# A change to a kernel

A Trainium2 kernel in raw Bass. Each change is traced through the code before it is run; then its result is given, and at the end why.

## The inputs

From the reference program:

~~~python
D_MODEL = 1024
BATCH = 1
SEQ = 512
DEPTH = 2
N_MIXERS = 2
N_META = 16
N_HEADS = 8
HEAD_DIM = D_MODEL // (2 * N_HEADS)
V_DIM = 2 * HEAD_DIM
CONV_WIDTH = 3
CONV_GROUPS = 8
D_FF = 4 * D_MODEL
Q_BLOCK = 128
RMS_EPS = 1e-6
N_ATTN_LAYERS = (DEPTH + 1) // 2
N_CONV_LAYERS = DEPTH // 2
DEPTH_2 = 1
CHUNK = 64
D_MIX = D_MODEL
D_POOL = D_MIX // 2
POOL_WINDOWS = (2, 4, 8, 16)
N_POOL_GROUPS = len(POOL_WINDOWS)
POOL_GROUP = D_POOL // N_POOL_GROUPS
D_RWKV = D_MIX - D_POOL
RWKV_HEAD = 64
N_RWKV_HEADS = D_RWKV // RWKV_HEAD
DECAY_LORA = 64
AAA_LORA = 64
D_SHIFT = 3 * D_RWKV + DECAY_LORA + AAA_LORA
D_IN = 2 * D_POOL + D_SHIFT + D_RWKV
NORM_EPS = 1e-6
GN_EPS = 64e-5
_drawn_inputs = setup_inputs
def setup_inputs(seed=0):
    out = dict(first_inputs(seed))
    for name, value in second_inputs(seed + 1).items():
        if name != "x":
            out[name + "_2"] = value
    return out
def setup_inputs(seed=0):
    import zlib
    import numpy as np
    out = dict(_drawn_inputs(seed))
    spreads = {}
    factors = {'pool_scale_2': 7.931,
     'a0_2': 6.386,
     'k_k_2': 21.71,
     'k_a_2': 3.415,
     'gn_gain_2': 6.109,
     'gn_bias_2': 28.195}
    for name, (base, spread) in spreads.items():
        noise = np.random.default_rng([zlib.crc32(name.encode()), seed]).standard_normal(out[name].shape)
        drawn = base * np.exp(spread * noise) if base else spread * noise
        out[name] = __import__('jax').numpy.asarray(drawn.astype(out[name].dtype))
    for name, factor in factors.items():
        out[name] = (out[name] * factor).astype(out[name].dtype)
    return out
~~~

## The kernel

This version passes the check below. Parts that the changes do not touch are left out, as marked.

~~~python
from contextlib import ExitStack
import math
import numpy as np
import concourse.bass as bass
from concourse import mybir
F32 = mybir.dt.float32
F32R = mybir.dt.float32r
ACT = mybir.ActivationFunctionType
ALU = mybir.AluOpType
P = 128
D = 1024
KT = D // P
META, SEQ = 16, 512
TOK = META + SEQ
# ... lines 15 to 20 left out
ALL = (0, TOK)
NEED = (META - (CW - 1), TOK)
OUT = (META, TOK)
SPLIT = META + SEQ // 2
BANK = 512
# ... lines 26 to 31 left out
C_IDENT, C_ONES, C_DIST = 0, P, 2 * P
C_BLK = C_DIST + TOK
# ... lines 34 to 37 left out
HD = 64
# ... lines 39 to 50 left out
def where(cols):
    a, b = cols
    off = BANK - SPLIT
    return [(a, SPLIT, a + off, BANK), (SPLIT, b, BANK, b + off)], slice(a + off, b + off)
def part(cols, half=None):
    return where(cols)[0] if half is None else [where(cols)[0][half]]
def block_part(cols, half=None):
    if cols[1] - cols[0] > BANK:
        return part(cols, half)
    mid = BANK + SPLIT - cols[0]
    return [[(*cols, BANK, 2 * BANK)], [(cols[0], SPLIT, BANK, mid)], [(SPLIT, cols[1], mid, 2 * BANK)]][
        0 if half is None else half + 1]
def block_slice(cols):
    p = block_part(cols)
    return slice(p[0][2], p[-1][3])
def tokens(cols, half=None, off=0):
    p = part(cols, half)
    return slice(p[0][0] - off, p[-1][1] - off)
# ... lines 69 to 80 left out
def square_slot(k, half):
    q = k + KT * half
    return q % 2, TOK // 2 * (q // 2 % 2)
def held(cols, j, half):
    w = cols[1] - cols[0]
    first = SPLIT - cols[0]
    if half is None:
        return [(j, 0, 0, w)] if w <= BANK else [(j, 0, 0, first), ((6, 7, 4, 5)[j], 0, first, w)]
    if half == 0:
        return [(j, 0, 0, first)]
    return [(j, first, first, w)] if w <= BANK else [((6, 7, 4, 5)[j], 0, first, w)]
def program(nc, xT, vecs, consts, mats, weights, out):
    NBLK = weights.shape[0]
    with ExitStack() as whole:
        def sb(name, shape, dt=F32, ctx=whole):
            return ctx.enter_context(nc.sbuf_tensor(name, shape, dt))
        def sem(name):
            return whole.enter_context(nc.semaphore(name))
        hres = sb("hres", [P, KT, TOK])
        vec = sb("vec", [P, V_END])
        con = sb("con", [P, C_END])
        raw = sb("raw", [P, 2, D])
        whi = sb("whi", [P, 4, D], F32R)
        wlo = sb("wlo", [P, 4, D], F32R)
        sq = sb("sq", [P, 2, TOK])
        acc = sb("acc", [P, TOK])
        rms = sb("rms", [P, TOK])
        rstd = sb("rstd", [P, 2, TOK])
        t1 = sb("t1", [P, 2, TOK])
        eps_t = sb("eps_t", [P, 2])
        warm = sb("warm", [P, 1])
        mat = sb("mat", [P, 2 * SEQ])
        first = ExitStack()
        xh = sb("xh", [P, KT, TOK], F32R, first)
        xl = sb("xl", [P, KT, TOK], F32R, first)
        NW = NEED[1] - NEED[0]
# ... lines 117 to 123 stand in the diff
            prob = sb("prob", [P, 2, 2, TOK], F32, attn)
# ... lines 125 to 131 stand in the diff
            coef = sb("coef", [P, 40], F32, attn)
# ... lines 133 to 139 stand in the diff
            ah.append(sb("ah1", [P, KT, NW], F32R, mlp))
            al.append(sb("al1", [P, KT, NW], F32R, mlp))
# ... lines 142 to 147 stand in the diff
                return sb(name, [P, *(shape or (NCH, CH))], F32, tri)
            def chain_mats(i):
                return [[mats_of(f"{n}{i}{x}") for x in range(2)] for n in ("MR", "BKt", "UV")]
            DL = [mats_of(f"DL{x}") for x in range(2)]
            Dm, Ya, Yb, Zb = (mats_of(n) for n in ("Dm", "Ya", "Yb", "Zb"))
            PB2, PB4 = (mats_of(n, 2, 2, 4, CH) for n in ("PB2", "PB4"))
            first_mats = chain_mats(0)
            MR, BKt, UV = zip(first_mats, chain_mats(1))
        second = ExitStack()
        x2h = sb("x2h", [P, KT, SEQ], F32R, second)
        x2l = sb("x2l", [P, KT, SEQ], F32R, second)
        sg, av, cs, Gp, Gt, Gi, k2 = (sb(n, [P, SEQ], F32, second) for n in ("sg", "av", "cs", "Gp", "Gt", "Gi", "k2"))
        kn, tw = acc[:, 0:SEQ], con[0:HD, C_DIST:C_DIST + SEQ]
        z = sb("z", [P, 13, 1 + SEQ], F32, second)
        zu = sb("zu", [P, 4, PAD + SEQ], F32, second)
        gate = sb("gate", [P, 8, SEQ], F32, second)
        BK = sb("BK", [P, PAIRS, NCH, 2, CH], F32, second)
        bonus = sb("bonus", [P, PAIRS, SEQ], F32, second)
        g_end = sb("g_end", [P, PAIRS, NCH], F32, second)
        Sg = sb("Sg", [P, CH], F32, second)
        ET, B8 = (b.rearrange("p (c t) -> p c t", t=CH) for b in (k2[:], z[:, 0, 1:]))
        second.close()
        at_ = sq[:, 0, 0:SEQ].rearrange("p (c t) -> p c t", t=CH)
        Wm = rstd[:, 1, 0:SEQ].rearrange("p (c t) -> p c t", t=CH)
        gn_y, gn_sd, gn_c = acc[:, 0:SEQ], rms[:, 0:SEQ], rstd[:, 0, 0:SEQ]
        G = [whole.enter_context(nc.psum_tensor(f"G{i}", [P, 2 * BANK], F32)) for i in range(2)]
        ST = whole.enter_context(nc.psum_tensor("ST", [P, 2 * BANK], F32))
        PO = whole.enter_context(nc.psum_tensor("PO", [P, BANK], F32))
        PV = whole.enter_context(nc.psum_tensor("PV", [P, BANK], F32))
# ... lines 177 to 180 left out
        hi_ready = sem("hi_ready"); lo_ready = sem("lo_ready")
        block_done = sem("block_done"); tile_out = sem("tile_out")
# ... lines 183 to 196 left out
        v_turned = sem("v_turned"); v_copied = sem("v_copied")
# ... lines 198 to 203 left out
        def S(name):
            if name not in sems:
                sems[name] = sem(name)
            return sems[name]
        def bank(n):
            return (G[0][:, 0:BANK], G[0][:, BANK:], G[1][:, 0:BANK], G[1][:, BANK:], ST[:, 0:BANK], ST[:, BANK:],
# ... lines 210 to 214 left out
        HALF = [slice(0, 4), slice(4, 8)]
        ROW = [slice(0, HD), slice(HD, P)]
        B_IN2, B_O2 = 192, 217
        ident = con[:, C_IDENT:C_IDENT + P]
# ... lines 219 to 244 left out
        def queries(i):
            return (0, META) if i == 0 else (META + P * (i - 1), P)
        def keys(i):
            return [(0, META)] + [(META + P * j, P) for j in range(i)]
        def span(i):
            return META + P * i
        def score_start(i):
            return BANK - META if span(i) > BANK else BANK
# ... lines 253 to 258 left out
        def qkv_acc(s):
            return G[s % 2 if s < 3 else 0]
# ... lines 261 to 298 left out
        def alpha(p, x, c):
            return z[ROW[x], 1 + p, 1 + CH * c:1 + CH * c + CH]
        def rcv(p, x, c):
            return z[ROW[x], 5 + p, 1 + CH * c:1 + CH * c + CH]
# ... lines 303 to 306 left out
        def _(sp):
# ... lines 308 to 313 left out
            load_rows(0)
            load_rows(1)
            sp.dma_start(con[:, 0:C_BLK], consts[:, 0:C_BLK]).then_inc(con_loaded, 16)
            for k in range(2, 5):
                load_rows(k)
            load_first(1)
            for k in range(5, KT):
                load_rows(k)
            sp.dma_start(con[:, C_BLK:], consts[:, C_BLK:]).then_inc(con2_loaded, 16)
            sp.dma_start(mat[:], mats).then_inc(mat_loaded, 16)
            def load(b, j, s):
                if isinstance(b, int) and b < 2:
                    return
                sp.wait_ge(lo_ready, b - 1)
                src = weights[b] if isinstance(b, int) else weights[bass.ds(b, 1)].rearrange("b p n -> p (b n)")
                sp.dma_start(raw[:, s % 2], src).then_inc(w_loaded[s % 2], 16)
            blocks(sp, 0, NBLK, load)
            for k in range(KT):
                sp.wait_ge(S("out_ready"), k + 1)
                sp.dma_start(out[k * P:(k + 1) * P, :], hres[:, k, META:]).then_inc(stored, 16)
            sp.wait_ge(stored, 16 * KT)
        @block.gpsimd
        def _(pool):
            def low(b, j, s):
                pool.wait_ge(hi_ready, b + 1)
                if not isinstance(b, int) or b >= 4:
                    pool.wait_ge(block_done, b - 3)
                nc.gpsimd.tensor_tensor(wlo[:, s], raw[:, s % 2], whi[:, s].bitcast(F32), ALU.subtract)\
                    .then_inc(lo_ready, 1)
            done = 0
            for b in (B_MLP[0], B_CI, B_MLP[1], B_IN2):
                blocks(pool, done, b - done, low)
                done = b + HELD
            blocks(pool, done, B_O2 + 3 - done, low)
            pool.wait_ge(tile_out, B_IN2 + 17)
            pool.wait_ge(S("BK_ready"), 4 * PAIRS)
            pool.wait_ge(S("pads_set"), 3)
            pool.wait_ge(con2_loaded, 16)
            n = 0
            for g, w in enumerate(POOL_W):
                src = zu[:, g]
                for i in range(g + 1):
                    dst = t1[:, i % 2]
                    sh = 1 << i
                    if n:
                        pool.wait_ge(S("pool_step"), n)
                    nc.gpsimd.tensor_tensor(dst[:, PAD:], src[:, PAD:], src[:, PAD - sh:PAD + SEQ - sh], ALU.add)\
                        .then_inc(S("pool_step"), 1)
                    src = dst
                    n += 1
                mean = (Gt, Gi, cs, Gp)[g]
                fix = con[:, C_PFIX + 16 * g:C_PFIX + 16 * g + 16]
                pool.wait_ge(S("pool_step"), n)
                nc.gpsimd.tensor_tensor(src[:, PAD:PAD + 16], src[:, PAD:PAD + 16], fix, ALU.mult)\
                    .then_inc(S("pool_step"), 1)
                pool.wait_ge(S("pool_step"), n + 1)
                nc.gpsimd.tensor_scalar(mean[:], src[:, PAD:], 1.0 / w, None, ALU.mult).then_inc(S("pool_step"), 1)
                pool.wait_ge(S("pool_step"), n + 2)
# ... lines 372 to 375 left out
        def _(act):
            def split(b, s):
# ... lines 378 to 384 left out
            def step(b0, n, evac=None):
                def body(b, j, s):
                    if isinstance(b, int):
                        split(b + HELD, s)
# ... lines 389 to 406 left out
            def post_squares(b0, i, cols, layer, n):
                s = 2 * i + 2
                new = b0 + KT
                for j in range(KT - HELD):
                    split(b0 + j + HELD, j)
                    act.wait_ge(tile_out, b0 + j + 1)
# ... lines 413 to 416 left out
                def half_square_of(j, half):
                    c = tokens(cols, half, cols[0])
                    if half:
                        act.wait_ge(tile_out, b0 + j + 1)
# ... lines 421 to 426 left out
                def input_row(k, half):
                    if k < KT:
                        c = tokens(cols, half)
                        act.wait_ge(h_ready, 2 * KT * i + KT * half + k + 1)
                        hi = x2h[:, k, tokens(cols, half, META)] if layer == 2 else xh[:, k, c]
# ... lines 432 to 434 left out
                def input_square(k, half):
# ... lines 436 to 439 left out
                    nc.scalar.activation(t1[:, r, o:o + c.stop - c.start], hres[:, k, c], ACT.Square).then_inc(sq_ready, 1)
# ... lines 441 to 443 left out
                split(new, 0)
# ... lines 445 to 448 left out
                split(new + 1, 1)
# ... lines 450 to 452 left out
                split(new + 2, 2)
# ... lines 454 to 456 left out
                split(new + 3, 3)
# ... lines 458 to 465 left out
            def mlp(layer, cols, i, pre):
                b0 = B_MLP[layer]
                w = cols[1] - cols[0]
                for c in range(FF_CHUNKS + 1):
                    if c < FF_CHUNKS:
                        f = 5 * layer + c + 1
                        def up(b, j, s4):
                            act.wait_ge(tile_out, b + 1)
                            nc.scalar.activation(tile(ah[f % 2], j, slice(0, w)), t1[:, s4 % 2, 0:w], ACT.Square)\
                                .then_inc(a_hi, 1)
                            act.wait_ge(a_ready, j + (8 * f - 1))
                            nc.scalar.activation(act2[:, s4 % 2, 0:w], t1[:, s4 % 2, 0:w], ACT.Square)\
# ... lines 478 to 486 left out
            split(0, 0)
            for k in range(KT):
                act.wait_ge(h_loaded[k], 16)
                if k in (4, 6):
                    split(k // 2 - 1, k // 2 - 1)
# ... lines 492 to 499 left out
            def turned_weights(t):
                i = t % 5
                rows = queries(i)[1]
# ... lines 503 to 508 left out
                nc.scalar.activation(aT[0:META, t % 2, 0, 0:rows], mb[0:META, m0:m0 + rows], ACT.Copy).then_inc(at_copied, 1)
            def attended(t):
                h, i = divmod(t, 5)
                rows = queries(i)[1]
# ... lines 513 to 515 left out
                nc.scalar.activation(o_all[0:rows, h % 2, i, :], PV[0:rows, 0:P], ACT.Copy, scale=rden[0:rows, 0, t:t + 1])\
# ... lines 517 to 520 left out
                nc.scalar.activation(o_sq[0:rows, :], o_all[0:rows, h % 2, i, :], ACT.Square, accum_out=oss[0:rows, t:t + 1])\
                    .then_inc(oss_ready, 1)
            def exponentials(n):
                rows, w = queries(n % 5)[1], span(n % 5)
                for c in range(2):
# ... lines 526 to 528 left out
                    nc.scalar.activation(prob[0:rows, n % 2, c, 0:w], negs[0:rows, n % 2, c, 0:w], ACT.Exp, scale=-1.0,
                                         bias=nmax[0:rows, c, n:n + 1], accum_out=den[0:rows, c, n:n + 1])\
# ... lines 531 to 534 left out
            for s in range(TURNS):
                prev, cur = tiles(s - 1), tiles(s)
                if cur and s % 3 == 0:
                    h = s // 3 - 1
                    act.wait_ge(v_turned, h + 1)
                    if h >= 2:
                        act.wait_ge(o_ready, 5 * (h - 1))
                    nc.scalar.activation(vtok[:, h % 2, 1:5, :], G[1][:, BANK:].rearrange("p (j v) -> p j v", v=P), ACT.Copy)\
                        .then_inc(v_copied, 1)
                    nc.scalar.activation(vtok[0:META, h % 2, 0, :], G[1][0:META, 0:P], ACT.Copy).then_inc(v_copied, 1)
# ... lines 545 to 563 left out
                if s < 24:
                    split(s + 3, (s + 3) % 4)
# ... lines 566 to 570 left out
                if s % 3 == 2 and s < 24:
# ... lines 572 to 575 left out
                    nc.scalar.activation(biasT[:, h % 2], con[:, C_DIST:C_DIST + TOK], ACT.Copy, scale=slope)\
                        .then_inc(bias_ready, 1)
                if prev and prev[-1] % 5 == 4:
                    h = prev[-1] // 5
                    act.wait_ge(oss_ready, 5 * (h + 1))
                    hs = slice(5 * h, 5 * h + 5)
# ... lines 582 to 584 left out
            split(B_AO + 3, 3)
            post_squares(B_AO, 0, NEED, 0, 2)
            mlp(0, NEED, 1, (1, 0))
            for j in range(KT):
                for r in range(3):
                    b = B_CI + 3 * j + r
                    split(b + HELD, b % 4)
# ... lines 592 to 595 left out
            for j in range(25):
                split(B_IN2 + j + HELD, (B_IN2 + j) % 4)
                p, i = feature_step(j)
                if j == 1:
                    act.wait_ge(S("shifted"), 1)
                    nc.scalar.activation(tw[:], z[0:HD, 0, 1:], ACT.Tanh).then_inc(S("tanh_ready"), 1)
# ... lines 602 to 617 left out
                for n in {20: range(4), 21: (4,), 22: (5,), 23: (6,), 24: (7,)}.get(j, ()):
                    act.wait_ge(tile_out, B_IN2 + 18 + n)
# ... lines 620 to 623 left out
            def system(p, name, g):
                n2 = 2 * p + g + 1
                if name == "rv":
                    act.wait_ge(S("rv_turned"), p + 1)
                    for x in range(2):
                        nc.scalar.activation(UV[p % 2][x][ROW[1 - x]], chunks(bank(0))[ROW[1 - x]], ACT.Copy)\
# ... lines 630 to 650 left out
            def tail(p, name, c):
# ... lines 652 to 656 left out
                elif name == "sd":
                    act.wait_ge(S("var_ready"), p + 1)
                    nc.scalar.activation(gn_sd, bank(7), ACT.Sqrt, scale=1.0 / HD, bias=eps_t[:, 1:2])\
# ... lines 660 to 667 left out
            for steps in (STEPS, ENDS):
# ... lines 669 to 671 left out
                for kind, n, name, g in steps:
# ... lines 673 to 676 left out
                    elif kind == out_ and n % KT == KT - 1:
                        b = B_O2 + n // KT + 4
                        split(b, b % 4)
            last_high(KT - 1)
            for j in range(KT):
                act.wait_ge(tile_out, B_O2 + j + 1)
                if j >= 2:
                    act.wait_ge(psq_added, POST_ADD * 4 + j - 1)
                nc.scalar.activation(sq[:, j % 2, 0:SEQ], hres[:, j, META:], ACT.Square).then_inc(psq_ready, 1)
            stat_root(9, OUT)
        @block.vector
        def _(dve):
            def stat_recip(s, cols, half=None):
                c = tokens(cols, half)
                dve.wait_ge(rms_ready, stat_count(s, half))
                nc.vector.reciprocal(rstd[:, s % 2, c], rms[:, c]).then_inc(rstd_ready, 1)
            def low_x(f, layer, n, k, cols, half=None):
# ... lines 694 to 696 left out
                o = tokens(cols, half, META) if layer == 2 else c
# ... lines 698 to 707 left out
            def tile_to_m(j, acc_of, c, pos, before, count):
                mt = tile(m, j, c)
                if before is None:
                    nc.vector.tensor_copy(mt, acc_of[:, pos]).then_inc(count, 1)
                else:
                    dve.wait_ge(tile_out, j + (before + 1))
                    nc.vector.tensor_tensor(mt, acc_of[:, pos], mt, ALU.add).then_inc(count, 1)
            def out_tiles(b0, cols, before):
                def body(b, j, s):
                    dve.wait_ge(block_done, b + 1)
                    tile_to_m(j, G[s % 2], slice(0, cols[1] - cols[0]), block_slice(cols), before, tile_out)
# ... lines 719 to 723 left out
            def last_tiles(i, b0, cols, before, norm, pre):
                s = 2 * i + 1
                new = b0 + KT
                def half_tile(j, half):
# ... lines 728 to 732 left out
                    tile_to_m(j, bank(j - HELD), c, slice(0, c.stop - c.start), before, tile_out if half else half_out)
                def scaled(k, half):
                    o = tokens(cols, half, cols[0])
                    nc.vector.scalar_tensor_tensor(m[:, k, o], m[:, k, o], gain(*norm, k), rstd[:, s % 2, tokens(cols, half)],
# ... lines 737 to 749 left out
                for j in range(KT - HELD):
                    dve.wait_ge(block_done, b0 + j + 1)
                    tile_to_m(j, G[j % 2], slice(0, cols[1] - cols[0]), block_slice(cols), before, tile_out)
# ... lines 753 to 784 left out
            def held_tile(n, b, cols):
                if n < HELD:
                    return [(bank(g)[:, p0:p0 + o1 - o0], slice(o0, o1)) for g, p0, o0, o1 in held(cols, n, None)]
                return [(G[b % 2][:, block_slice(cols)], slice(0, cols[1] - cols[0]))]
            def mlp(layer, cols, s):
                b0 = B_MLP[layer]
                pos = block_slice(cols)
                w = cols[1] - cols[0]
                for c in range(FF_CHUNKS):
                    if c < FF_CHUNKS:
                        f = 5 * layer + c + 1
                        n0 = 32 * layer + 8 * c
                        def low(j, s4):
                            dve.wait_ge(a_hi, j + (8 * f + 1))
                            dve.wait_ge(sqr_ready, j + (n0 + 1))
                            nc.vector.tensor_tensor(tile(al[f % 2], j, slice(0, w)), act2[:, s4 % 2, 0:w],
                                                    tile(ah[f % 2], j, slice(0, w)).bitcast(F32), ALU.subtract)\
                                .then_inc(a_ready, 1)
                        def up(b, j, s4):
                            dve.wait_ge(block_done, b + 1)
                            if n0 or c or not isinstance(j, int) or j >= 2:
                                dve.wait_ge(sqr_ready, j + (n0 - 1))
                            pieces = [(G[s4 % 2][:, pos], slice(0, w))]
                            if c == 0:
                                pieces = held_tile(j, s4, cols)
                            for ps, o in pieces:
                                last = nc.vector.scalar_tensor_tensor(t1[:, s4 % 2, o], ps, 0.0,
                                                                      rstd[:, s % 2, cols[0] + o.start:cols[0] + o.stop],
                                                                      ALU.max, ALU.mult)
                            last.then_inc(tile_out, 1)
                            low(j, s4)
                        if c == 0:
                            for j in range(8):
                                up(b0 + UP[c] + j, j, (b0 + UP[c] + j) % 4)
                        else:
                            blocks(dve, b0 + UP[c], 8, up)
                    if 1 <= c < FF_CHUNKS:
                        out_tiles(b0 + DOWN[c - 1], cols, None if c == 1 else b0 + DOWN[c - 2])
# ... lines 823 to 828 stand in the diff
                nc.vector.tensor_tensor_reduce(lamt[:, a, :], lam[:, a, 0, :], lam[:, a, 1, :], 1.0, 0.0, ALU.mult,
                                               ALU.add, lamd[:, a:a + 1]).then_inc(lam_prod, 1)
            nc.vector.tensor_scalar(gsub[:], vec[:, V_SUBLN:V_SUBLN + 1], 1.0 - LAM_INIT, None, ALU.mult)\
                .then_inc(lam_ready, 1)
            for k in range(KT):
                low_x(0, 0, 0, k, ALL)
            stat_recip(0, ALL)
            dve.wait_ge(lam_exp, 1)
            nc.vector.tensor_scalar(lamd[:, 4:5], lamd[:, 3:4], lamd[:, 2:3], -LAM_INIT, ALU.subtract, ALU.add)\
                .then_inc(lam_ready, 1)
            dve.wait_ge(rstd_ready, 1)
            dve.wait_ge(lam_ready, 2)
            _, pos = where(ALL)
            def scale_heads(h):
                hs = slice(5 * h, 5 * h + 5)
                dve.wait_ge(orms_ready, h + 1)
                nc.vector.reciprocal(orstd[:, hs], orms[:, hs]).then_inc(orstd_ready, 1)
                dve.wait_ge(orstd_ready, h + 1)
                if h >= 2:
                    dve.wait_ge(ot_ready, h - 1)
                for i in range(5):
                    rows = queries(i)[1]
                    t = 5 * h + i
                    nc.vector.tensor_scalar(o_sc[0:rows, h % 2, i, :], o_all[0:rows, h % 2, i, :], orstd[0:rows, t:t + 1],
                                            None, ALU.mult).then_inc(osc_ready, 1)
            def differences(t):
                i = t % 5
                rows, w = queries(i)[1], span(i)
                dve.wait_ge(prob_ready, 2 * t + 2)
                nc.vector.reciprocal(rden[0:rows, :, t:t + 1], den[0:rows, :, t:t + 1]).then_inc(coef_step, 1)
                dve.wait_ge(coef_step, 2 * t + 1)
                nc.vector.scalar_tensor_tensor(coef[0:rows, t:t + 1], rden[0:rows, 1, t:t + 1], lamd[0:rows, 4:5],
                                               den[0:rows, 0, t:t + 1], ALU.mult, ALU.mult).then_inc(coef_step, 1)
                dve.wait_ge(coef_step, 2 * t + 2)
                nc.vector.scalar_tensor_tensor(prob[0:rows, t % 2, 1, 0:w], prob[0:rows, t % 2, 1, 0:w],
                                               coef[0:rows, t:t + 1], prob[0:rows, t % 2, 0, 0:w],
                                               ALU.mult, ALU.add).then_inc(a_done, 1)
            def head_low(h):
                dve.wait_ge(a_hi, h + 1)
                nc.vector.scalar_tensor_tensor(al[0][:, h, :], ST[:, where(NEED)[1]], gsub[:, 0:1],
                                               ah[0][:, h, :].bitcast(F32), ALU.mult, ALU.subtract).then_inc(a_ready, 1)
            for s in range(TURNS):
                cur = tiles(s)
                if s % 3 == 2 and turned_head(s) is not None:
                    head_low(turned_head(s))
                for n in cur:
                    h, i = divmod(n, 5)
                    q0, rows = queries(i)
                    w = span(i)
                    sh = META + P * 3 - q0
                    dve.wait_ge(bias_ready, h + 1)
                    for c in range(2):
                        dve.wait_ge(scores_ready, 2 * n + c + 1)
                        if n >= 2:
                            dve.wait_ge(prob_ready, 2 * n + c - 3)
                        nc.vector.tensor_tensor_reduce(negs[0:rows, n % 2, c, 0:w], (G[1], ST)[c][0:rows, score_start(i):score_start(i) + w],
                                                       biasT[0:rows, h % 2, sh:sh + w], -1.0, 3e38, ALU.add, ALU.min,
                                                       nmax[0:rows, c, n:n + 1]).then_inc(negs_ready, 1)
                if s % 3 == 1 and 0 <= (s - 7) // 3 < HEADS - 1:
                    scale_heads((s - 7) // 3)
                for t in cur[:1]:
                    differences(t)
# ... lines 891 to 898 stand in the diff
            head_low(HEADS - 1)
            last_tiles(0, B_AO, NEED, None, (0, 1), (0, 2))
            mlp(0, NEED, 2)
            last_tiles(1, B_MLP[0] + DOWN[3], NEED, B_MLP[0] + DOWN[2], (0, 3), (1, 0))
            for j in range(KT):
                for r in range(3):
                    b = B_CI + 3 * j + r
                    dve.wait_ge(block_done, b + 1)
                    if j >= 1 and r == 0:
                        dve.wait_ge(conv_step, 5 * j)
                    for ps, o in held_tile(3 * j + r, b, NEED):
                        last = nc.vector.scalar_tensor_tensor(cb[:, r, o], ps, 1.0,
                                                              rstd[:, 0, NEED[0] + o.start:NEED[0] + o.stop],
                                                              ALU.mult, ALU.mult)
                    last.then_inc(tile_out, 1)
                dve.wait_ge(tile_out, B_CI + 3 * j + 3)
                taps = [vec[:, V_CONV + CW * j + i:V_CONV + CW * j + i + 1] for i in range(CW)]
                nc.vector.tensor_tensor(cb[:, 2, :], cb[:, 2, :], cb[:, 1, :], ALU.mult).then_inc(conv_step, 1)
                dve.wait_ge(conv_step, 5 * j + 1)
                y = m[:, j, 2:2 + SEQ]
                nc.vector.tensor_scalar(y, cb[:, 2, 0:SEQ], taps[0], None, ALU.mult).then_inc(conv_step, 1)
                dve.wait_ge(conv_step, 5 * j + 2)
                for i in (1, 2):
                    nc.vector.scalar_tensor_tensor(y, cb[:, 2, i:i + SEQ], taps[i], y, ALU.mult, ALU.add)\
                        .then_inc(conv_step, 1)
                    dve.wait_ge(conv_step, 5 * j + 2 + i)
# ... lines 925 to 935 left out
            nc.vector.memset(t1[:, :, 0:PAD], 0.0).then_inc(S("pads_set"), 1)
            dve.wait_ge(S("pads_set"), 3)
            for j in range(25):
# ... lines 939 to 941 left out
                for ps, _ in held_tile(j, b, OUT):
                    nc.vector.scalar_tensor_tensor(dst, ps, 1.0, rstd[:, 0, META:], ALU.mult, ALU.mult).then_inc(tile_out, 1)
                if 1 <= j <= 13:
                    i = j - 1
                    zi = z[:, Z_SLOT[i]]
                    dve.wait_ge(tile_out, b)
                    if i >= 2:
                        dve.wait_ge(S("shifted"), i - 1)
                    nc.vector.tensor_tensor(t1[:, i % 2, PAD:], zi[:, 0:SEQ], zi[:, 1:], ALU.subtract)\
                        .then_inc(S("shift_step"), 1)
                    dve.wait_ge(S("shift_step"), i + 1)
                    nc.vector.scalar_tensor_tensor(zi[:, 1:], t1[:, i % 2, PAD:], col(V_MU, Z_SLOT[i]), zi[:, 1:], ALU.mult,
# ... lines 954 to 993 left out
                elif i == 4:
# ... lines 995 to 998 left out
                    for x in range(2):
                        r = ROW[x]
# ... lines 1001 to 1006 left out
            def system(p, name, k):
# ... lines 1008 to 1013 left out
                if name == "gram":
                    dve.wait_ge(S("gram_ready"), n2)
                    for x in range(2):
                        r = ROW[x]
# ... lines 1018 to 1028 left out
                elif name == "rv":
                    dve.wait_ge(S("gram_out"), 12 * (p + 1))
                    for x in range(2):
                        r = ROW[x]
                        eye = con[r, C_IDENT + HD * x:C_IDENT + HD * x + HD].unsqueeze(1).to_broadcast([HD, NCH, CH])
# ... lines 1034 to 1047 left out
            def tail(p, name, c):
                U = UV[p % 2]
                if name == "u":
                    if c == 0:
                        dve.wait_ge(S("q_out"), p + 1)
                        for x in range(2):
                            nc.vector.tensor_copy(U[x][ROW[x], 0, :], BK[ROW[x], p, 0, 0, :]).then_inc(S("u_out"), 1)
# ... lines 1055 to 1060 left out
                    for x in range(2):
                        nc.vector.tensor_tensor(U[x][ROW[x], c, :], bank(6)[ROW[x], 0:CH], BK[ROW[x], p, c, 0, :], ALU.add)\
# ... lines 1063 to 1073 left out
                elif name == "mu":
                    dve.wait_ge(S("yt_out"), p + 1)
                    dve.wait_ge(S("mu_ready"), p + 1)
                    nc.vector.scalar_tensor_tensor(gn_c, bank(7), -1.0 / HD, gn_y, ALU.mult, ALU.add)\
                        .then_inc(S("yc_ready"), 1)
                elif name == "norm":
                    if c < 4:
                        if c == 0:
                            dve.wait_ge(S("sd_ready"), p + 1)
                        q = slice(P * c, P * c + P)
# ... lines 1084 to 1119 left out
            for j in range(KT):
# ... lines 1121 to 1124 left out
                nc.vector.tensor_tensor(hres[:, j, META:], bank(j), hres[:, j, META:], ALU.add).then_inc(tile_out, 1)
# ... lines 1126 to 1129 left out
            for k in range(KT):
                nc.vector.scalar_tensor_tensor(hres[:, k, META:], hres[:, k, META:], col(V_FG, k), rstd[:, 1, META:], ALU.mult,
                                               ALU.mult).then_inc(S("out_ready"), 1)
        @block.tensor
        def _(pe):
            def stat_tile(s, k, cols, half=None):
# ... lines 1136 to 1138 left out
                for t0, t1_, p0, p1 in part(cols, half):
                    if s == 0:
                        squares = sq[:, k % 2, t0:t1_]
                    else:
                        r, o = square_slot(k, half)
                        squares = t1[:, r, o:o + t1_ - t0]
# ... lines 1145 to 1161 left out
            def some(to, w, ks, hi, lo, off, pieces):
                for k in ks:
                    ws = slice(k * P, k * P + P)
# ... lines 1165 to 1168 left out
            def begin(b):
                pe.wait_ge(lo_ready, b + 1)
                if not isinstance(b, int) or b >= 2:
                    pe.wait_ge(tile_out, b - 1)
            def first_blocks(i, b0, hi, lo, cols):
                s = 2 * i + 2
                off = META if hi is x2h else 0
                def rows(j, ks, half):
                    (g, p0, o0, o1), = held(cols, j, half)
                    some(bank(g), j, ks, hi, lo, off, [(cols[0] + o0, cols[0] + o1, p0, p0 + o1 - o0)])
                def start(j):
                    pe.wait_ge(lo_ready, b0 + j + 1)
                    pe.wait_ge(tile_out, b0 + j - 3)
                for half in range(2):
# ... lines 1183 to 1185 left out
                    for k in range(KT):
# ... lines 1187 to 1189 left out
                        for j in range(2):
                            rows(j, [k], half)
# ... lines 1192 to 1197 left out
                    for j in range(2, HELD):
# ... lines 1199 to 1202 left out
                        rows(j, range(KT), half)
                        if half:
                            last_of[0].then_inc(block_done, 1)
            def last_blocks(i, b0, hi, lo, cols):
                def rows(j, ks, half):
                    t = tokens(cols, half)
                    some(bank(j - HELD), j % 4, ks, hi, lo, cols[0], [(t.start, t.stop, 0, t.stop - t.start)])
                for j in range(HELD, KT):
                    pe.wait_ge(lo_ready, b0 + j + 1)
                    pe.wait_ge(tile_out, b0 + (HELD - 1 if j < HELD + 2 else HELD))
                    rows(j, range(KT), 0)
                    last_of[0].then_inc(half_done, 1)
                for j in range(HELD, KT):
                    pe.wait_ge(half_out, HELD * i + j - HELD + 1)
                    if j == HELD:
                        rows(j, range(3), 1)
                        post_stat(2 * i + 1, cols, 0)
                    rows(j, range(3 if j == HELD else 0, KT), 1)
                    last_of[0].then_inc(block_done, 1)
            def product(b0, n, ready, first, hi, lo, cols, off, stat=None, lead=False, start=None, end=None, skip=0):
                def body(b, j, s, lead=False):
                    begin(b)
                    for k in range(KT):
# ... lines 1226 to 1229 left out
                        some(G[s % 2], s, [k], hi, lo, META if hi is x2h else off, block_part(cols))
# ... lines 1231 to 1233 left out
                    return
                if start is not None:
                    first_blocks(start, b0, hi, lo, cols)
                    skip = HELD
                for j in range(skip, 4):
                    body(b0 + j, j, (b0 + j) % 4, j == 0)
                done = 4
                if n - 4 >= 8:
                    with pe.Fori(0, (n - 4) // 4) as i:
                        for u in range(4):
                            body(i * 4 + (b0 + 4 + u), i * 4 + (4 + u), (b0 + u) % 4)
                    done = 4 + (n - 4) // 4 * 4
                for j in range(done, n if end is None else n - HELD):
                    body(b0 + j, j, (b0 + j) % 4)
                if end is not None:
                    last_blocks(end, b0, hi, lo, cols)
            def scores(n):
                h, i = divmod(n, 5)
                q0, rows = queries(i)
                pe.wait_ge(tile_out, 3 * h + 2)
                for c in range(2):
                    if n >= 1:
                        pe.wait_ge(negs_ready, 2 * n + c - 1)
                    if c == 0:
                        pe.wait_ge(v_copied, 2 * (h + 1))
                    elif n == 0:
# ... lines 1260 to 1273 stand in the diff
                rows = queries(i)[1]
                pe.wait_ge(a_done, t + 1)
                if t >= 1:
                    pe.wait_ge(at_copied, t)
                    if i == 4:
                        pe.wait_ge(o_copied, t)
                pr = prob[:, t % 2, 1]
                for j in range(1, i + 1):
                    nc.tensor.transpose(PO[:, P * (j - 1):P * j], pr[:, META + P * (j - 1):META + P * j], ident)
                mb, m0 = meta_bank(i)
                nc.tensor.transpose(mb[0:META, m0:m0 + rows], pr[0:rows, 0:META], ident[0:rows, 0:rows]).then_inc(at_ready, 1)
            def values(t):
                h, i = divmod(t, 5)
                rows = queries(i)[1]
                pe.wait_ge(at_copied, t + 1)
                if t >= 1:
                    pe.wait_ge(o_copied, t)
                for j, (_, nk) in enumerate(keys(i)):
                    last = nc.tensor.matmul(PV[0:rows, 0:P], aT[0:nk, t % 2, j, 0:rows], vtok[0:nk, h % 2, j, :],
                                            start=j == 0, stop=j == i)
                last.then_inc(o_ready, 1)
            def turn_values(h):
                pe.wait_ge(tile_out, 3 * h + 3)
# ... lines 1297 to 1305 stand in the diff
                for i in range(5):
                    q0, rows = queries(i)
                    p0 = q0 + BANK - SPLIT
                    last = nc.tensor.transpose(ST[:, p0:p0 + rows], o_sc[0:rows, h % 2, i, :], ident[0:rows, 0:rows])
                last.then_inc(ot_ready, 1)
            def quarter(s, i):
                ks = range(2 * i, 2 * i + 2)
                if s < 24:
                    if i == 0:
                        pe.wait_ge(lo_ready, s + 1)
                        if s >= 2:
                            pe.wait_ge(tile_out, s - 1 if s < 3 else s)
                    some(qkv_acc(s), s % 4, ks, xh, xl, 0, part(ALL))
                    if i == 3:
                        last_of[0].then_inc(block_done, 1)
                elif s - 24 == i:
                    if i == 0:
                        pe.wait_ge(lo_ready, B_AO + 1)
                        pe.wait_ge(tile_out, B_AO)
                    heads_out(0, ks)
            def heads_out(j, ks):
                pe.wait_ge(a_ready, ks[-1] + 1)
# ... lines 1328 to 1333 stand in the diff
                prev, cur = tiles(s - 1), tiles(s)
                if s % 3 == 0:
                    if cur:
                        turn_values(s // 3 - 1)
                    quarter(s, 0)
                    for n in cur[:1]:
                        scores(n)
                    quarter(s, 1)
                    for n in cur[1:]:
                        scores(n)
                    quarter(s, 2)
                    for t in prev:
                        turn_weights(t)
                    if s < TURNS - 1:
                        quarter(s, 3)
                    for t in prev:
                        values(t)
                    if s == TURNS - 1:
                        pe.wait_ge(lo_ready, B_AO + 2)
                        pe.wait_ge(negs_ready, 10 * HEADS)
                        heads_out(0, [HEADS - 2])
                        heads_out(1, range(HEADS - 1))
                        turn_head(HEADS - 1, s)
                        for j in range(2):
                            heads_out(j, [HEADS - 1])
                else:
                    if s % 3 == 2 and turned_head(s) is not None:
# ... lines 1361 to 1405 left out
            for j in range(25):
# ... lines 1407 to 1418 left out
                if i == 0:
                    ps = slice(P * p, P * p + P)
# ... lines 1421 to 1425 left out
                    mm(bank(4), mat[0:HD, ps], tw[:]).then_inc(S("ww_ready"), 1)
                    mm(bank(5), mat[HD:P, ps], z[HD:P, 0, 1:]).then_inc(S("aa_ready"), 1)
# ... lines 1428 to 1437 left out
            def eye(x, c):
                return con[ROW[x], C_IDENT + HD * x:C_IDENT + HD * x + HD]
            def at4(b):
                return lambda x, c: bank(b + c // 4)[ROW[x], CH * (c % 4):CH * (c % 4) + CH]
            def at8(b, swap=False):
                return lambda x, c: bank(b)[ROW[1 - x if swap else x], CH * c:CH * c + CH]
            def of(t):
                return lambda x, c: t[ROW[x], c, :]
            def kind_of(t, kind):
                return lambda x, c: t[ROW[x], c // 4, kind, c % 4, :]
            def system(p, name, g):
                n2 = 2 * p + g + 1
                DT = lambda x, c: DL[x][ROW[x], c, :]
                LakT = lambda x, c: DL[x][ROW[1 - x], c, :]
                al = lambda x, c: alpha(p, x, c)
                halves = range(2)
                if name == "gram":
                    if p == 0 and g == 0:
                        pe.wait_ge(S("BK_ready"), 4 * PAIRS)
                        pe.wait_ge(tile_out, B_IN2 + 25)
                    elif p:
                        pe.wait_ge(S(("w_out", "bk_out")[g]), (1 + g) * p)
                    for c in range(4 * g, 4 * g + 4):
                        for x in range(2):
                            last = mm(bank(2 * (1 - x) + g)[:, 2 * CH * (c % 4):2 * CH * (c % 4 + 1)]
                                      .rearrange("p (k t) -> p k t", t=CH), BK[ROW[x], p, c].rearrange("p k t -> p (k t)"),
                                      z[ROW[x], 1 + p:6 + p:4, 1 + CH * c:1 + CH * c + CH])
                    last.then_inc(S("gram_ready"), 1)
                elif name == "lm":
                    if p:
                        pe.wait_ge(S(("q_out", "pt_out")[g]), p)
                    both(at4(4), al, lambda x, c: BK[ROW[x], p, c, x, :], g).then_inc(S("lm_ready"), 1)
                elif name == "rv":
                    pe.wait_ge(S("gram_out"), 12 * p + 6)
                    pe.wait_ge(S("bonus_ready"), PAIRS)
                    for h in halves:
                        last = both(at8(0, True), lambda x, c: z[ROW[x], 9 + p, 1 + CH * c:1 + CH * c + CH], eye, h)
# ... lines 1475 to 1480 left out
                elif name == "D2":
                    pe.wait_ge(S("gram_out"), 12 * p + 6 * (g + 1))
                    pe.wait_ge(S("D_out"), n2)
                    both(lambda x, c: bank(2 + g)[ROW[x], CH * (c % 4):CH * (c % 4) + CH], DT, of(Dm), g)
                    both(lambda x, c: bank(2 + g)[ROW[x], CH * (4 + c % 4):CH * (5 + c % 4)], of(Dm), DT, g)\
                        .then_inc(S("d2_ready"), 1)
                elif name == "bk":
# ... lines 1488 to 1491 left out
                    for c in range(NCH):
                        last = nc.tensor.transpose(bank(g)[:, CH * c:CH * c + CH],
                                                   BK[ROW[g], p, c].rearrange("p k t -> p (k t)"), eye(g, c))
                    last.then_inc(S("bk_turned"), 1)
                elif name == "w":
                    pe.wait_ge(S("bk_out"), 2 * p + 1)
                    for h in halves:
                        last = both(at8(0), LakT, lambda x, c: UV[p % 2][x][ROW[1 - x], c, :], h)
                    last.then_inc(S("w_ready"), 1)
                elif name == "D4":
                    pe.wait_ge(S("d2_out"), n2)
                    both(lambda x, c: bank(2 + g)[ROW[x], CH * (c % 4):CH * (c % 4) + CH], kind_of(PB2, 1), kind_of(PB2, 0), g)
                    both(lambda x, c: bank(2 + g)[ROW[x], CH * (4 + c % 4):CH * (5 + c % 4)], kind_of(PB2, 0),
# ... lines 1505 to 1539 left out
            def outputs(p, c):
                for x in range(2):
                    last = mm(at8(7)(x, c), UV[p % 2][x][:, c, :], MR[p % 2][x][:, c, :], stop=c == 0)
                if c >= 1:
                    for x in range(2):
                        last = mm(at8(7)(x, c), state(p, c)[ROW[x]], rcv(p, x, c), start=False)
                return last
            def tail(p, name, c):
                U = UV[p % 2]
                if name == "u" and c:
# ... lines 1550 to 1552 left out
                    for x in range(2):
                        last = mm(bank(6)[ROW[x], 0:CH], BK[ROW[x], p, c, 1, :], state(p, c)[ROW[x]])
# ... lines 1555 to 1561 left out
                elif name == "s":
# ... lines 1563 to 1565 left out
                    for x in range(2):
                        last = mm(bank(6)[ROW[x], CH:2 * CH], BKt[p % 2][x][:, c, :], U[x][:, c, :])
# ... lines 1568 to 1577 left out
            def last_tile(i):
# ... lines 1579 to 1588 left out
                w, ws = (B_O2 + i // KT) % 4, slice(P * (i % KT), P * (i % KT) + P)
# ... lines 1590 to 1617 left out
def kernel(**inputs):
# ... lines 1619 to 1631 left out
    dist = np.arange(TOK)[None, :] - META - 3 * P - q
    dist = np.where(dist > 0, MASKED, dist)
    heads = np.kron(np.eye(2), np.ones((HD, HD)))
# ... lines 1635 to 1640 left out
    pos = np.arange(16)
    fix = np.concatenate([w / np.minimum(pos + 1, w) for w in POOL_W])
# ... lines 1643 to 1657 left out
    last = weight_blocks(a["w_out_2"][0])
    last = np.stack([last[o, :, k * P:k * P + P] for o, k in O2_TILES])
# ... lines 1660 to 1670 left out
~~~

## The check

Each version is built for the chip and then run in the instruction-level simulator with its race detector on. The run must end, and the outputs must be finite and agree with the reference within bounds. A version can fail by a data race, a semaphore race, a deadlock, NaN or inf, wrong values, a read of memory that it has not written, or a refusal by the build. The simulator fills memory that was never written with NaN and refuses most reads of bytes that still belong to an earlier tile. The race detector takes semaphore waits and drains, with what follows from them, as order. Queue order serves between TensorE's matmuls and transposes, except in the row-tile case below; on another engine it does not order a compute instruction's write after an earlier compute instruction's read, whatever the distance. It also counts as data races, when nothing orders them, two engines on one PSUM bank and 32-partition quadrant, reads included; two matmuls from different row tiles of one tiling mode into one bank and quadrant; and two Pool instructions in which different Q7 cores both read or both write the same 16 partitions, the cores being counted from each operand's start partition. A wait on an engine's compute instruction covers its earlier compute instructions. Most reads of SBUF or PSUM bytes last written under another tensor's name are refused, padding included.

## Change 1, to the kernel above

~~~diff
--- before.py
+++ after.py
@@ -117,7 +117,9 @@
         ah = [sb("ah0", [P, KT, NW], F32R, first)]
         al = [sb("al0", [P, KT, NW], F32R, first)]
         with ExitStack() as attn:
-            qT, kT, vT = (sb(n, [P, 2, TOK], F32, attn) for n in ("qT", "kT", "vT"))
+            qT = sb("qT", [P, 2, 2, TOK], F32, attn)
+            kT = sb("kT", [P, 2, TOK], F32, attn)
+            vT = sb("vT", [P, TOK], F32, attn)
             o_all = sb("o_all", [P, 2, 5, P], F32, attn)
             biasT = sb("biasT", [P, 2, TOK], F32, attn)
             negs = sb("negs", [P, 2, 2, TOK], F32, attn)
@@ -125,7 +127,6 @@
             aT = sb("aT", [P, 2, 5, P], F32, attn)
             vtok = sb("vtok", [P, 2, 5, P], F32, attn)
             o_sc = sb("o_sc", [P, 2, 5, P], F32, attn)
-            o_sq = sb("o_sq", [P, P], F32, attn)
             nmax = sb("nmax", [P, 2, 40], F32, attn)
             den = sb("den", [P, 2, 40], F32, attn)
             rden = sb("rden", [P, 2, 40], F32, attn)
@@ -133,7 +134,6 @@
             oss = sb("oss", [P, 40], F32, attn)
             orms = sb("orms", [P, 40], F32, attn)
             orstd = sb("orstd", [P, 40], F32, attn)
-            lamt = sb("lamt", [P, 2, 64], F32, attn)
             lamd = sb("lamd", [P, 8], F32, attn)
             gsub = sb("gsub", [P, 1], F32, attn)
         with ExitStack() as mlp:
@@ -142,6 +142,7 @@
             m = sb("m", [P, KT, NW], F32, mlp)
             cb = sb("cb", [P, 3, NW], F32, mlp)
             act2 = cb[:, 0:2]
+        o_sq, lamt = t1[:, 0, 0:P], t1[:, 1, 0:P].rearrange("p (a n) -> p a n", a=2)
         first.close()
         with ExitStack() as tri:
             def mats_of(name, *shape):
@@ -823,6 +824,8 @@
             nc.vector.memset(eps_t[:, 0:1], EPS).then_inc(oss_set, 1)
             nc.vector.memset(eps_t[:, 1:2], GN_EPS).then_inc(oss_set, 1)
             nc.vector.memset(oss[:], 1.0).then_inc(oss_set, 1)
+            for c in range(2):
+                nc.vector.memset(qT[ROW[1 - c], :, c, :], 0.0).then_inc(S("q_padded"), 1)
             dve.wait_ge(vec_loaded, 16)
             lam = vec[:, V_LAM:V_LAM + 256].rearrange("p (a b n) -> p a b n", a=2, b=2)
             for a in range(2):
@@ -891,8 +894,15 @@
                 if s < 24:
                     h, r = divmod(s, 3)
                     dve.wait_ge(block_done, s + 1)
-                    nc.vector.scalar_tensor_tensor((qT, kT, vT)[r][:, h % 2, :], qkv_acc(s)[:, pos], 0.125 if r == 0 else 1.0,
-                                                   rstd[:, 0, :], ALU.mult, ALU.mult).then_inc(tile_out, 1)
+                    if r == 0:
+                        for c in range(2):
+                            f = ROW[c]
+                            last = nc.vector.scalar_tensor_tensor(qT[f, h % 2, c, :], qkv_acc(s)[f, pos], 0.125, rstd[f, 0, :],
+                                                                  ALU.mult, ALU.mult)
+                        last.then_inc(tile_out, 1)
+                    else:
+                        nc.vector.scalar_tensor_tensor(kT[:, h % 2, :] if r == 1 else vT[:], qkv_acc(s)[:, pos], 1.0,
+                                                       rstd[:, 0, :], ALU.mult, ALU.mult).then_inc(tile_out, 1)
                 for t in cur[1:]:
                     differences(t)
             scale_heads(HEADS - 1)
@@ -1260,14 +1270,13 @@
                         pe.wait_ge(rms_ready, 1)
                     elif i == 4 and h >= 1:
                         pe.wait_ge(a_ready, h)
-                    f = slice(64 * c, 64 * c + 64)
                     ps = (G[1], ST)[c]
-                    qs = qT[f, h % 2, q0:q0 + rows]
+                    qs = qT[:, h % 2, c, q0:q0 + rows]
                     w = span(i)
                     split = w - BANK if w > BANK else 0
                     if split:
-                        nc.tensor.matmul(ps[0:rows, BANK - split:BANK], qs, kT[f, h % 2, 0:split], start=True, stop=True)
-                    nc.tensor.matmul(ps[0:rows, BANK:BANK + w - split], qs, kT[f, h % 2, split:w], start=True, stop=True)\
+                        nc.tensor.matmul(ps[0:rows, BANK - split:BANK], qs, kT[:, h % 2, 0:split], start=True, stop=True)
+                    nc.tensor.matmul(ps[0:rows, BANK:BANK + w - split], qs, kT[:, h % 2, split:w], start=True, stop=True)\
                         .then_inc(scores_ready, 1)
             def turn_weights(t):
                 i = t % 5
@@ -1297,9 +1306,9 @@
                 if h >= 1:
                     pe.wait_ge(negs_ready, 10 * h)
                 for j in range(4):
-                    nc.tensor.transpose(G[1][:, BANK + P * j:BANK + P * j + P], vT[:, h % 2, META + P * j:META + P * j + P],
+                    nc.tensor.transpose(G[1][:, BANK + P * j:BANK + P * j + P], vT[:, META + P * j:META + P * j + P],
                                         ident)
-                nc.tensor.transpose(G[1][0:META, 0:P], vT[:, h % 2, 0:META], ident).then_inc(v_turned, 1)
+                nc.tensor.transpose(G[1][0:META, 0:P], vT[:, 0:META], ident).then_inc(v_turned, 1)
             def turn_head(h, s):
                 pe.wait_ge(osc_ready, 5 * (h + 1))
                 pe.wait_ge(negs_ready, 10 * HEADS if s == TURNS - 1 else 2 * tiles(s)[0])
@@ -1328,6 +1337,7 @@
                 some(G[j], j, ks, ah[0], al[0], NEED[0], part(NEED))
                 if ks[-1] == HEADS - 1:
                     last_of[0].then_inc(block_done, 1)
+            pe.wait_ge(S("q_padded"), 2)
             pe.wait_ge(con_loaded, 16)
             product(B_QKV, 1, x_ready, 0, xh, xl, ALL, 0, 0, lead=True)
             for s in range(1, TURNS):
~~~

### Trace

**Step 1, inventory in diff order.**
- Allocation: qT becomes [P,2,2,TOK], kT stays [P,2,TOK], vT loses its two slots. o_sq and lamt are dropped as tensors.
- After the mlp scope: o_sq = `t1[:, 0, 0:P]`, lamt = a view of `t1[:, 1, 0:P]` as 2 x 64.
- Vector start: two memsets of the unused qT halves, each incrementing q_padded.
- Vector turns: the q copy becomes two half-partition instructions, with one tile_out increment on the second. k and v keep one instruction.
- scores: K grows from 64 to 128 partitions, with qT[:, h%2, c] against all of kT.
- turn_values: reads the single vT.
- Tensor start: wait q_padded >= 2.

**Step 2, space.** Bytes per partition for the attention layout:
- qT 8448 + kT 4224 + vT 2112 = 14784. o_all 5120, biasT 4224, negs 8448, prob 8448, aT, vtok and o_sc 15360 together, nmax/den/rden 960, coef 160, oss/orms/orstd 480, lamd and gsub 36. Sum 58020.
- Whole: hres 16896, raw 8192, whi and wlo 32768, sq 4224, acc and rms 4224, rstd 4224, t1 4224, eps_t and warm 12, mat 4096. Sum 78860.
- first: xh and xl 33792, ah0 and al0 at 8·514·4 each, 32896. Sum 66688.
- Subtotal 203568. The printed uses of con (ident, ones, 528 distances, 128 block columns, 64 fix columns) suggest about 976 columns, 3904 bytes: 207472.

The Trainium skill's SBUF page leaves about 208 KiB, so about 5,400 bytes remain for vec and padding. V_END is left out. Its printed uses (256 lambda values, 24 taps, gains, 13 mu columns and small vectors) suggest near 400 columns, 1600 bytes. About 3.8 KB remain before padding. Growth is 2112 − 1024 = 1088 bytes. It appears to fit, but V_END cannot be settled here.

**Step 3, does the shifted layout break the overlay by mlp?** Offsets in the region after the change: qT 0, kT 8448, vT 12672, o_all 14784, biasT 19904, negs 24128, prob 32576, aT 41024, vtok 46144, o_sc 51264, nmax 56384. The mlp tensors are ah1 0, al1 16448, m 32896, cb 49344 to 55512.
- m now meets prob, aT and vtok. The Vector engine writes m after waits on B_AO's block_done, which follow the last values and turn_head on TensorE.
- cb newly meets the tail of vtok as well as o_sc. Both are read by TensorE, before that same block_done. act2 in cb is written after tile_out waits that follow from it.
- gsub and lamd stay above 55512.

No overlay loses its order.

**Step 4, are the zero halves complete and ordered?** c=0 clears ROW[1] = 64..127 of `qT[..., 0, :]`. c=1 clears ROW[0] of `qT[..., 1, :]`. Both slots and all 528 columns are covered. The data copy writes `f = ROW[c]`, the complement. So every partition that `qT[:, h % 2, c, q0:q0 + rows]` reads is written under qT's name. The product for c=0 is q[0:64]·k[0:64] + 0·k[64:128], with k finite: the old score exactly. TensorE waits q_padded >= 2 before its first product. The memsets stand before `dve.wait_ge(vec_loaded, 16)` and wait on nothing, so there is no cycle. Two increments from one engine and a wait for their total leave no ambiguous count.

**Step 5, the split q copy.** Inputs: PSUM `qkv_acc(s)[f, pos]` and SBUF `rstd[f, 0, :]`, output at the same start partition, 0 or 64. There is one PSUM tensor and one SBUF tensor, all fp32, shapes 64 x 528. Only the second increments tile_out; under the check's rule a wait on it covers the first. Count over s=0: one increment, as before. scores(0) waits tile_out >= 2, covering q and k.

**Step 6, qT and kT reuse.** At s=6 (h=2) the Vector engine writes slot 0, last read by head 0's scores. turn_values sits at s = 3h+3 and shows head 0 attended over turns 3..5. The write waits block_done >= 7, from the last matmul of quarter(6, 3), behind those scores. The last q, s=21, waits 22, behind head 5's scores of turns 18..20.

**Step 7, is one vT slot enough?** First trip: v of head 0 is written at s=2, turn_values(0) runs at s=3 after tile_out >= 3. The next v write is at s=5, after block_done >= 6. That increment belongs to quarter(5, 3), two turns after the transposes of turn 3. Middle, h=4: read at s=15, overwritten at s=17 after block_done 18. Last: v of head 7 at s=23, read at s=24, no later writer. The skill's TensorE page states that matmuls complete in program order, and transposes are matmuls. The transposes still use 128 partitions, and `vT[:, 0:META]` gives 16 rows out.

**Step 8, scores on the array.** K=128, at most 128 stationary columns, moving width w − split. For i=4, w = 528, split 16: banks 496..512 and 512..1024, each piece inside one bank. G[1] and ST remain separate. Using full rows removes the old pair of row tiles and adds none.

**Step 9, o_sq in t1.** Who else touches t1 during attention? stat_tile takes `sq` for s == 0 and t1 only for later statistics. Apart from lamt (step 10), the Vector engine's t1 writes begin in mlp, and the pool's come after `pool.wait_ge(tile_out, B_IN2 + 17)`. ScalarE writes o_sq per tile and nobody reads it. Could later t1 square writes race with the last one? `act.wait_ge(oss_ready, 5 * (h + 1))`, at h=7, covers all 40. The input rows ScalarE squares next wait for h_ready. The bodies of low_x and half_square_of are left out.

**Step 10, lamt in t1.** The view gives [P,2,64], and `lamt[:, a, :]` gives 64 columns, matching lam. It occupies slot 1, o_sq slot 0, so the two engines never share bytes. The reductions' useful result goes to lamd. The next visible writer of slot 1, ScalarE's input_square, comes after h_ready waits on the Vector engine, far later in its stream. The views are made while t1 is live in `whole`.

**Step 11, weighing.** No printed line gives a failure. The riskiest new access is the single-slot vT overwrite, closed by `dve.wait_ge(block_done, s + 1)`. What remains is the unseen V_END in the space total and any hidden t1 use in omitted lines. The forecast is a pass.

Verdict before the run: it passes the check (chance of passing: 88 in 100).

### Result

The version passed the check.

## Why change 1 passed

A near version failed with a data race:

~~~text
RaceCondition: Serialization hazard (Pool instruction with Q7 core 0 writing SBUF partitions 64-79 then Pool instruction with Q7 core 4 writing SBUF partitions 64-79): the earlier instruction is Pool instruction #5 and engine Pool is only synchronized with Pool instructions through #4 when the current instruction issues; two Q7 cores both reading, or both writing, the same 16 SBUF partitions at the same time can corrupt data and hang the Pool engine (seen on trn2 hardware). Make the Pool engine wait for the earlier instruction's completion before it issues the current one.
Earlier instruction:
[cut]
~~~

From that version to this one:

~~~diff
--- before.py
+++ after.py
@@ -342,6 +342,4 @@
                 nc.gpsimd.tensor_tensor(wlo[:, s], raw[:, s % 2], whi[:, s].bitcast(F32), ALU.subtract)\
                     .then_inc(lo_ready, 1)
-            for c in range(2):
-                nc.gpsimd.memset(qT[HD * (1 - c):HD * (2 - c), :, c, :], 0.0).then_inc(S("q_padded"), 1)
             done = 0
             for b in (B_MLP[0], B_CI, B_MLP[1], B_IN2):
@@ -827,4 +825,6 @@
             nc.vector.memset(eps_t[:, 1:2], GN_EPS).then_inc(oss_set, 1)
             nc.vector.memset(oss[:], 1.0).then_inc(oss_set, 1)
+            for c in range(2):
+                nc.vector.memset(qT[ROW[1 - c], :, c, :], 0.0).then_inc(S("q_padded"), 1)
             dve.wait_ge(vec_loaded, 16)
             lam = vec[:, V_LAM:V_LAM + 256].rearrange("p (a b n) -> p a b n", a=2, b=2)
~~~

The delicate spot is the clearing of the unused `qT` halves, since `scores` now contracts all 128 partitions.

`nc.vector.memset(qT[ROW[1 - c], :, c, :], 0.0)` clears partitions 64 to 127 for c=0 and 0 to 63 for c=1. The data copy writes the complement `ROW[c]`, and `pe.wait_ge(S("q_padded"), 2)` orders both memsets before TensorE's first product. Every term added to a score is therefore zero times a finite k.

The near version differs only in issuing these memsets on Pool. The message has core 0, then core 4, writing partitions 64-79. With cores counted from the operand's start, core 0 writes 64-79 only when the operand starts at 64, as the c=0 memset does. Core 4 writes them when an operand starts at 0 and spans them. The c=1 memset stops at partition 63, so the later instruction is likely a 128-partition `wlo` subtraction in `low`. The second instruction is cut from the message.

`low` waits for `hi_ready`, which does not cover the memset. The bytes differ, but the message's rule concerns partitions. The Trainium skill's GPSIMD page also says consecutive Pool instructions are no barrier between cores. In the passing version the printed Pool instructions start at partition 0, so the core map never shifts.

The trace in hindsight. The forecast was right. Step 4 decided it: full coverage by the two memsets, complementary data copies, and the wait for `q_padded` at 2. The trace did not consider what the same memsets would do on Pool, but the printed version has none there. Step 2 guessed `V_END` near 400 columns and con at about 976; the completed build settles that the layout fits, not those values. Step 9 rested partly on the left-out bodies of `low_x` and `half_square_of`; the pass shows no fault there in the simulator. The chip was not run.

To carry over. When a fill of a partition half is placed on or moved to Pool, count the Q7 cores from its start partition and compare them with neighbouring Pool instructions on the same partitions, even at other bytes, unless a completion wait separates them.
